# Regrouping the SBUF tile pools: the weight staging ring and the transposed activations get pools of their own, and the pools a new order

A Trainium2 kernel in Tile, reviewed for correctness before it was run.

## The reference

~~~python
import jax, jax.numpy as jnp
from jax import lax
import numpy as np
D_MODEL = 1024
BATCH = 1
SEQ = 512
DEPTH = 2
CHUNK = 64
EPS = 1e-6
ROPE_THETA = 10000.0
N_BRANCH = 3
GM_GROUPS = 4
GM_GROUP_DIM = 128
GM_WIDTH = GM_GROUPS * GM_GROUP_DIM
GM_BLOCK = 128
ATT_HEADS = 4
ATT_HEAD_DIM = 128
ATT_WIDTH = ATT_HEADS * ATT_HEAD_DIM
IDX_HEADS = 8
IDX_DIM = 64
TOPK_MAX = 256
Q_BLOCK = 128
LRU_BLOCKS = 8
LRU_BLOCK_DIM = 64
LRU_WIDTH = LRU_BLOCKS * LRU_BLOCK_DIM
LRU_CONV = 4
LRU_C = 8.0
FFN_DIM = 2816
FFN_CONV = 3
IN_SIZES = (GM_WIDTH, GM_WIDTH, ATT_WIDTH, ATT_WIDTH, ATT_WIDTH,
            IDX_HEADS * IDX_DIM, IDX_DIM, IDX_HEADS, LRU_WIDTH, LRU_WIDTH)
IN_SPLITS = tuple(int(v) for v in np.cumsum(IN_SIZES)[:-1])
D_IN = int(sum(IN_SIZES))
BRANCH_WIDTH = 512
kernel_name = 'hybrid_gmlp_dsa_rglru_convffn_block'
def rms_norm(x, g):
    xf = x.astype(jnp.float32)
    y = xf * lax.rsqrt(jnp.mean(xf * xf, axis=-1, keepdims=True) + EPS)
    return (y * g).astype(x.dtype)
def layer_norm(x, g):
    xf = x.astype(jnp.float32)
    mu = jnp.mean(xf, axis=-1, keepdims=True)
    xc = xf - mu
    var = jnp.mean(xc * xc, axis=-1, keepdims=True)
    return (xc * lax.rsqrt(var + EPS) * g).astype(x.dtype)
def rope_tables(seq, dim):
    inv = 1.0 / (ROPE_THETA ** (jnp.arange(0, dim, 2, dtype=jnp.float32) / dim))
    ang = jnp.arange(seq, dtype=jnp.float32)[:, None] * inv[None, :]
    return jnp.cos(ang), jnp.sin(ang)
def apply_rope(x, cos, sin):
    x1, x2 = jnp.split(x.astype(jnp.float32), 2, axis=-1)
    cs = cos[None, :, None, :]
    sn = sin[None, :, None, :]
    return jnp.concatenate([x1 * cs - x2 * sn, x2 * cs + x1 * sn], axis=-1).astype(x.dtype)
def causal_dwconv(x, w, b):
    kw = w.shape[0]
    y = lax.conv_general_dilated(
        x, w[:, None, :].astype(x.dtype), window_strides=(1,), padding=[(kw - 1, 0)],
        dimension_numbers=('NWC', 'WIO', 'NWC'), feature_group_count=x.shape[-1])
    return y + b
def gmlp_spatial_gate(u, v, g_v, w_s, b_s):
    bsz, seq, _ = u.shape
    v = layer_norm(v, g_v)
    nb = seq // GM_BLOCK
    v = v.reshape(bsz, nb, GM_BLOCK, GM_GROUPS, GM_GROUP_DIM)
    pos = jnp.arange(GM_BLOCK)
    mask = (pos[:, None] // CHUNK) >= (pos[None, :] // CHUNK)
    w = jnp.where(mask[None], w_s, 0.0)
    mixed = jnp.einsum('gts,bnsgc->bntgc', w, v) + b_s.T[None, None, :, :, None]
    return u * mixed.reshape(bsz, seq, GM_WIDTH)
def dsa_attention(q, k, v, qi, ki, wi, topk):
    bsz, seq = q.shape[0], q.shape[1]
    n_qb = seq // Q_BLOCK
    key_chunk = jnp.arange(seq) // CHUNK
    def one_block(i):
        start = i * Q_BLOCK
        qb = lax.dynamic_slice_in_dim(q, start, Q_BLOCK, axis=1)
        qib = lax.dynamic_slice_in_dim(qi, start, Q_BLOCK, axis=1)
        wib = lax.dynamic_slice_in_dim(wi, start, Q_BLOCK, axis=1)
        q_chunk = (start + jnp.arange(Q_BLOCK)) // CHUNK
        logits = jnp.einsum('bqhd,bsd->bqhs', qib, ki).astype(jnp.float32) * (IDX_DIM ** -0.5)
        score = jnp.einsum('bqhs,bqh->bqs', jax.nn.relu(logits),
                           wib.astype(jnp.float32)) * (IDX_HEADS ** -0.5)
        admissible = key_chunk[None, :] <= q_chunk[:, None]
        score = jnp.where(admissible[None], score, -jnp.inf)
        _, idx = lax.top_k(score, topk)
        valid = (idx // CHUNK) <= q_chunk[None, :, None]
        kg = jax.vmap(lambda kb, ib: kb[ib])(k, idx)
        vg = jax.vmap(lambda vb, ib: vb[ib])(v, idx)
        s = jnp.einsum('bqhd,bqkhd->bhqk', qb, kg).astype(jnp.float32) * (ATT_HEAD_DIM ** -0.5)
        s = jnp.where(valid[:, None], s, -jnp.inf)
        p = jax.nn.softmax(s, axis=-1).astype(v.dtype)
        o = jnp.einsum('bhqk,bqkhd->bqhd', p, vg)
        return o.reshape(bsz, Q_BLOCK, ATT_WIDTH)
    out = lax.map(one_block, jnp.arange(n_qb))
    return out.transpose(1, 0, 2, 3).reshape(bsz, seq, ATT_WIDTH)
def rg_lru_branch(xb, gate, conv_w, conv_b, w_r, b_r, w_i, b_i, lam):
    bsz, seq, _ = xb.shape
    xc = causal_dwconv(xb, conv_w, conv_b)
    xg = xc.reshape(bsz, seq, LRU_BLOCKS, LRU_BLOCK_DIM)
    r = jax.nn.sigmoid(jnp.einsum('bsnc,ncd->bsnd', xg, w_r).reshape(bsz, seq, LRU_WIDTH) + b_r)
    i = jax.nn.sigmoid(jnp.einsum('bsnc,ncd->bsnd', xg, w_i).reshape(bsz, seq, LRU_WIDTH) + b_i)
    log_a = -LRU_C * r.astype(jnp.float32) * jax.nn.softplus(-lam.astype(jnp.float32))
    a = jnp.exp(log_a)
    b = jnp.sqrt(-jnp.expm1(2.0 * log_a)) * (i * xc).astype(jnp.float32)
    def combine(left, right):
        a1, b1 = left
        a2, b2 = right
        return a1 * a2, a2 * b1 + b2
    _, h = lax.associative_scan(combine, (a, b), axis=1)
    return h.astype(xb.dtype) * jax.nn.gelu(gate)
def conv_ffn(h, w_up, conv_w, conv_b, w_down):
    z = causal_dwconv(h @ w_up, conv_w, conv_b)
    g, val = jnp.split(z, 2, axis=-1)
    return (jax.nn.silu(g) * val) @ w_down
def setup_inputs(seed: int = 0) -> dict:
    key = jax.random.key(seed)
    ks = jax.random.split(key, 32)
    f32 = jnp.float32
    def nrm(k, shape, scale):
        return scale * jax.random.normal(k, shape, f32)
    def gain(k, shape, s=0.05):
        return 1.0 + s * jax.random.normal(k, shape, f32)
    p = jax.random.uniform(ks[17], (DEPTH, LRU_WIDTH), f32, 0.9, 0.999) ** (1.0 / LRU_C)
    lam = jnp.log(p) - jnp.log1p(-p)
    return {
        'x': nrm(ks[0], (BATCH, SEQ, D_MODEL), 1.0),
        'c': nrm(ks[1], (BATCH, D_MODEL), 1.0),
        'w_mod': nrm(ks[2], (DEPTH, D_MODEL, 6 * D_MODEL), 0.5 * D_MODEL ** -0.5),
        'b_mod': nrm(ks[3], (DEPTH, 6 * D_MODEL), 0.01),
        'g_pre1': gain(ks[4], (DEPTH, D_MODEL)),
        'g_post1': gain(ks[5], (DEPTH, D_MODEL)),
        'w_in': nrm(ks[6], (DEPTH, D_MODEL, D_IN), D_MODEL ** -0.5),
        'gm_v_g': gain(ks[7], (DEPTH, GM_WIDTH)),
        'gm_w_s': nrm(ks[8], (DEPTH, GM_GROUPS, GM_BLOCK, GM_BLOCK), GM_BLOCK ** -0.5),
        'gm_b_s': gain(ks[9], (DEPTH, GM_GROUPS, GM_BLOCK), 0.1),
        'lru_conv_w': nrm(ks[10], (DEPTH, LRU_CONV, LRU_WIDTH), LRU_CONV ** -0.5),
        'lru_conv_b': nrm(ks[11], (DEPTH, LRU_WIDTH), 0.01),
        'lru_w_r': nrm(ks[12], (DEPTH, LRU_BLOCKS, LRU_BLOCK_DIM, LRU_BLOCK_DIM), LRU_BLOCK_DIM ** -0.5),
        'lru_b_r': nrm(ks[13], (DEPTH, LRU_WIDTH), 0.01),
        'lru_w_i': nrm(ks[14], (DEPTH, LRU_BLOCKS, LRU_BLOCK_DIM, LRU_BLOCK_DIM), LRU_BLOCK_DIM ** -0.5),
        'lru_b_i': nrm(ks[15], (DEPTH, LRU_WIDTH), 0.01),
        'lru_lam': lam,
        'w_branch': nrm(ks[18], (DEPTH, N_BRANCH, BRANCH_WIDTH, D_MODEL), BRANCH_WIDTH ** -0.5),
        'w_gate': nrm(ks[19], (DEPTH, D_MODEL, N_BRANCH * D_MODEL), D_MODEL ** -0.5),
        'b_gate': nrm(ks[20], (DEPTH, N_BRANCH * D_MODEL), 0.01),
        'w_o': nrm(ks[21], (DEPTH, D_MODEL, D_MODEL), D_MODEL ** -0.5),
        'g_pre2': gain(ks[22], (DEPTH, D_MODEL)),
        'g_post2': gain(ks[23], (DEPTH, D_MODEL)),
        'ffn_w_up': nrm(ks[24], (DEPTH, D_MODEL, 2 * FFN_DIM), D_MODEL ** -0.5),
        'ffn_conv_w': nrm(ks[25], (DEPTH, FFN_CONV, 2 * FFN_DIM), FFN_CONV ** -0.5),
        'ffn_conv_b': nrm(ks[26], (DEPTH, 2 * FFN_DIM), 0.01),
        'ffn_w_down': nrm(ks[27], (DEPTH, FFN_DIM, D_MODEL), FFN_DIM ** -0.5),
    }
def reference(x, c, w_mod, b_mod, g_pre1, g_post1, w_in, gm_v_g, gm_w_s, gm_b_s,
              lru_conv_w, lru_conv_b, lru_w_r, lru_b_r, lru_w_i, lru_b_i, lru_lam,
              w_branch, w_gate, b_gate, w_o, g_pre2, g_post2,
              ffn_w_up, ffn_conv_w, ffn_conv_b, ffn_w_down):
    bsz, seq, _ = x.shape
    topk = min(TOPK_MAX, seq // 4)
    cos_a, sin_a = rope_tables(seq, ATT_HEAD_DIM)
    cos_i, sin_i = rope_tables(seq, IDX_DIM)
    c_act = jax.nn.silu(c)
    for l in range(DEPTH):
        mod = c_act @ w_mod[l] + b_mod[l]
        sh1, sc1, gt1, sh2, sc2, gt2 = jnp.split(mod[:, None, :], 6, axis=-1)
        h = rms_norm(x, g_pre1[l]) * (1.0 + sc1) + sh1
        gu, gv, q, k, v, qi, ki, wi, lx, lg = jnp.split(h @ w_in[l], IN_SPLITS, axis=-1)
        y_a = gmlp_spatial_gate(jax.nn.gelu(gu), jax.nn.gelu(gv), gm_v_g[l], gm_w_s[l], gm_b_s[l])
        q = apply_rope(q.reshape(bsz, seq, ATT_HEADS, ATT_HEAD_DIM), cos_a, sin_a)
        k = apply_rope(k.reshape(bsz, seq, ATT_HEADS, ATT_HEAD_DIM), cos_a, sin_a)
        v = v.reshape(bsz, seq, ATT_HEADS, ATT_HEAD_DIM)
        qi = apply_rope(qi.reshape(bsz, seq, IDX_HEADS, IDX_DIM), cos_i, sin_i)
        ki = apply_rope(ki[:, :, None, :], cos_i, sin_i)[:, :, 0, :]
        y_b = dsa_attention(q, k, v, qi, ki, wi, topk)
        y_c = rg_lru_branch(lx, lg, lru_conv_w[l], lru_conv_b[l], lru_w_r[l], lru_b_r[l],
                            lru_w_i[l], lru_b_i[l], lru_lam[l])
        g_a, g_b, g_c = jnp.split(jax.nn.sigmoid(h @ w_gate[l] + b_gate[l]), N_BRANCH, axis=-1)
        merged = (g_a * (y_a @ w_branch[l, 0]) + g_b * (y_b @ w_branch[l, 1])
                  + g_c * (y_c @ w_branch[l, 2]))
        x = x + gt1 * rms_norm(merged @ w_o[l], g_post1[l])
        h2 = rms_norm(x, g_pre2[l]) * (1.0 + sc2) + sh2
        f = conv_ffn(h2, ffn_w_up[l], ffn_conv_w[l], ffn_conv_b[l], ffn_w_down[l])
        x = x + gt2 * rms_norm(f, g_post2[l])
    return x
_first_inputs = setup_inputs
def setup_inputs(seed=0):
    import zlib
    import numpy as np
    out = dict(_first_inputs(seed))
    spreads = {}
    factors = {'gm_v_g': 6.458,
     'gm_b_s': 2.813,
     'lru_conv_b': 5.851,
     'lru_b_r': 8.0,
     'lru_b_i': 8.0,
     'b_gate': 8.0,
     'g_post2': 2.928,
     'ffn_conv_b': 8.0}
    for name, (base, spread) in spreads.items():
        noise = np.random.default_rng([zlib.crc32(name.encode()), seed]).standard_normal(out[name].shape)
        drawn = base * np.exp(spread * noise) if base else spread * noise
        out[name] = __import__('jax').numpy.asarray(drawn.astype(out[name].dtype))
    for name, factor in factors.items():
        out[name] = (out[name] * factor).astype(out[name].dtype)
    return out
_narrow_inputs = setup_inputs
def setup_inputs(seed=0):
    out = dict(_narrow_inputs(seed))
    wider = {'gm_v_g': 3.29,
     'gm_b_s': 3.11,
     'lru_conv_b': 3.08,
     'lru_w_r': 3.78,
     'lru_b_r': 12.0,
     'lru_b_i': 12.0,
     'b_gate': 4.59}
    for name, times in wider.items():
        mean = out[name].mean()
        out[name] = (mean + times * (out[name] - mean)).astype(out[name].dtype)
    return out
_drawn_inputs = setup_inputs
def setup_inputs(seed=0):
    import zlib
    import numpy as np
    out = dict(_drawn_inputs(seed))
    spreads = {}
    factors = {'lru_b_r': 5.897}
    for name, (base, spread) in spreads.items():
        noise = np.random.default_rng([zlib.crc32(name.encode()), seed]).standard_normal(out[name].shape)
        drawn = base * np.exp(spread * noise) if base else spread * noise
        out[name] = __import__('jax').numpy.asarray(drawn.astype(out[name].dtype))
    for name, factor in factors.items():
        out[name] = (out[name] * factor).astype(out[name].dtype)
    return out
~~~

## The kernel before

This version passed the check below.

~~~python
from contextlib import ExitStack
import numpy as np
import concourse.bass as bass
import concourse.tile as tile
from concourse import mybir
from concourse._compat import with_exitstack
F32 = mybir.dt.float32
F32R = mybir.dt.float32r
I32 = mybir.dt.int32
AF = mybir.ActivationFunctionType
ALU = mybir.AluOpType
AX = mybir.AxisListType
P = 128
D = 1024
KT = D // P
SEQ = 512
TB = SEQ // P
DEPTH = 2
FFN = 2816
FT = FFN // P
EPS = 1e-6
NEG = -1.0e30
TOPK = 128
C_Q, C_K, C_V, C_QI, C_KI, C_WI, C_LX, C_LG = 1024, 1536, 2048, 2560, 3072, 3136, 3144, 3656
O_CW, O_CB, O_BR, O_BI, O_LAM, O_GV, O_BG, O_FW, O_FB, O_SH = (
    0, 16, 20, 24, 28, 32, 36, 60, 192, 236)
NCOL = 244
K_ID, K_ONE, K_M, K_CA, K_SA, K_CI, K_SI = 0, 128, 256, 257, 769, 1281, 1793
NCST = 2305
def unit_names():
    n = [("lx", j) for j in range(4)]
    n += [("qi", j) for j in range(4)] + [("ki", 0)]
    n += [("lg", j) for j in range(4)]
    n += [("gv", t) for t in range(4)] + [("gu", j) for j in range(4)]
    def branch(b):
        r = []
        for p in range(4):
            r += [("gate", b, 2 * p), ("gate", b, 2 * p + 1), ("br", b, p)]
        return r
    n += branch(2)
    n += [("v", t) for t in range(4)]
    for j in range(4):
        n += [("k", j), ("q", j)]
    n += branch(0) + branch(1)
    n += [("wo", k) for k in range(KT)]
    for j in range(FT):
        n += [("up", j), ("up", FT + j)]
    n += [("dn", k) for k in range(FT)]
    return n
UNITS = unit_names()
NU = len(UNITS)
@with_exitstack
def trunk_kernel(ctx: ExitStack, tc: tile.TileContext, x, cc, wm, wu, cp, rows, gmw, gmb, lruw, cst, out):
    nc = tc.nc
    RB = 5
    LA = 3
    NS = 39
    NST = 6
    TAIL = 4
    NHALF = 4
    one = ctx.enter_context(tc.tile_pool(name="one", bufs=1))
    wp = ctx.enter_context(tc.tile_pool(name="wp", bufs=1))
    sp = ctx.enter_context(tc.tile_pool(name="sp", bufs=1))
    pp = ctx.enter_context(tc.tile_pool(name="pp", bufs=8, space=bass.MemoryType.PSUM))
    dp = ctx.enter_context(tc.tile_pool(name="dp", bufs=1, space=bass.MemoryType.DRAM))
    ctx.enter_context(tc.manual_schedule())
    V, A_, G_, T_ = nc.vector, nc.scalar, nc.gpsimd, nc.tensor
    cnt = [0]
    def nm(s):
        cnt[0] += 1
        return f"{s}_{cnt[0]}"
    def S(dt=F32, shape=None):
        return sp.tile(shape or [P, 512], dt, tag="S", name=nm("s"), bufs=NS)
    def small(w=8, dt=F32):
        return sp.tile([P, w], dt, tag="sm", name=nm("sm"), bufs=32)
    def bank(shape=None):
        return pp.tile(shape or [P, 512], F32, tag="ps", name=nm("ps"))
    def act(o, i, f, bias=0.0, scale=1.0, acc=None):
        if acc is None:
            A_.activation(o, i, f, bias=bias, scale=scale)
        else:
            A_.activation(o, i, f, bias=bias, scale=scale, accum_out=acc)
    def copy(o, i, scale=1.0):
        A_.activation(o, i, AF.Copy, scale=scale)
    def tt(o, a, b, op, eng=None):
        (eng or V).tensor_tensor(o, a, b, op)
    def ts(o, a, s1, s2, op0, op1=None, eng=None):
        if op1 is None:
            (eng or V).tensor_scalar(o, a, s1, None, op0=op0)
        else:
            (eng or V).tensor_scalar(o, a, s1, s2, op0=op0, op1=op1)
    def stt(o, a, s, b, op0, op1):
        V.scalar_tensor_tensor(o, a, s, b, op0=op0, op1=op1)
    M, AD, SU = ALU.mult, ALU.add, ALU.subtract
    def mm(o, l, r, start, stop):
        T_.matmul(o, l, r, start=start, stop=stop)
    def mm3(o, l, r, start, stop):
        (lh, ll), (rh, rl) = l, r
        T_.matmul(o, lh, rh, start=start, stop=False)
        T_.matmul(o, lh, rl, start=False, stop=False)
        T_.matmul(o, ll, rh, start=False, stop=stop)
    class Weight:
        def __init__(self, hi, lo):
            self.hi, self.lo = hi, lo
        def __call__(self, c0, n):
            if len(self.hi) == 1:
                return self.hi[0][:, c0:c0 + n], self.lo[0][:, c0:c0 + n]
            i, c = divmod(c0, 512)
            return self.hi[i][:, c:c + n], self.lo[i][:, c:c + n]
    class Stream:
        def __init__(self):
            self.cur = 0
            self.nd = 0
            self.ncv = 0
            self.hold = None
            self.st = {}
            self.w = {}
        def dma(self, upto):
            while self.nd < min(upto, DEPTH * NU):
                t = wp.tile([P, 1024], F32, tag="wst", name=nm("wst"), bufs=NST)
                l, u = divmod(self.nd, NU)
                nc.sync.dma_start(t, wu[l, u])
                self.st[self.nd] = t
                self.nd += 1
        def conv(self, upto, eng=None):
            lim = (self.cur if self.hold is None else self.hold) + RB
            while self.ncv < min(upto, lim, DEPTH * NU):
                self.dma(self.ncv + 1)
                t = self.st.pop(self.ncv)
                h = wp.tile([P, 1024], F32R, tag="wh", name=nm("wh"), bufs=RB)
                lo = wp.tile([P, 1024], F32R, tag="wl", name=nm("wl"), bufs=RB)
                copy(h, t)
                tt(lo, t, h.bitcast(F32), SU, eng)
                self.w[self.ncv] = Weight([h], [lo])
                self.ncv += 1
                self.dma(self.ncv + 4)
        def extra(self, n):
            for _ in range(n):
                self.dma(self.ncv + 1)
                t = self.st.pop(self.ncv)
                hs, ls = [], []
                for i in range(2):
                    h, lo = S(F32R), S(F32R)
                    sl = slice(i * 512, (i + 1) * 512)
                    copy(h, t[:, sl])
                    tt(lo, t[:, sl], h.bitcast(F32), SU)
                    hs.append(h)
                    ls.append(lo)
                self.w[self.ncv] = Weight(hs, ls)
                self.ncv += 1
                self.dma(self.ncv + 4)
        def get(self, kind):
            assert UNITS[self.cur % NU][0] == kind, (UNITS[self.cur % NU], kind)
            self.conv(self.cur + 1 + LA)
            w = self.w.pop(self.cur)
            self.cur += 1
            return w
    W = Stream()
    class Bg:
        def __init__(self):
            self.tasks = []
            self.low = []
            self.every = 1
            self.slot = 0
        def add(self, gen, first=False):
            self.tasks.insert(0 if first else len(self.tasks), [gen, 0])
        def pump(self, budget):
            self.slot += 1
            if self.low and self.slot % self.every == 0:
                if next(self.low[0], None) is None:
                    self.low.pop(0)
            for t in list(self.tasks):
                if t not in self.tasks:
                    continue
                while budget > 0 and t[1] <= self.slot:
                    try:
                        c = next(t[0])
                    except StopIteration:
                        self.tasks.remove(t)
                        break
                    if c < 0:
                        t[1] = self.slot - c
                    else:
                        budget -= c
        def drain(self):
            while self.tasks or self.low:
                self.pump(100.0)
    B = Bg()
    def rsqrt(h):
        y = small(1)
        G_.tensor_tensor(y, h, mhalf, ALU.pow)
        return y
    ks = one.tile([P, NCST], F32, name="ks")
    nc.scalar.dma_start(ks[:, :K_CA], cst[:, :K_CA])
    ident = ks[:, K_ID:K_ID + P]
    ones = ks[:, K_ONE:K_ONE + P]
    onesr = one.tile([P, P], F32R, name="onesr")
    copy(onesr, ones)
    cos_a, sin_a = ks[:, K_CA:K_CA + 512], ks[:, K_SA:K_SA + 512]
    cos_i, sin_i = ks[:, K_CI:K_CI + 512], ks[:, K_SI:K_SI + 512]
    craw = one.tile([P, KT], F32, name="craw")
    nc.scalar.dma_start(craw, cc)
    cact = one.tile([P, KT], F32, name="cact")
    act(cact, craw, AF.Silu)
    epsc = one.tile([P, 1], F32, name="epsc")
    G_.memset(epsc, EPS)
    mhalf = one.tile([P, 1], F32, name="mhalf")
    G_.memset(mhalf, -0.5)
    junk = one.tile([P, 512], F32, name="junk")
    bias0 = one.tile([P, P], F32, name="bias0")
    G_.memset(bias0, 0.0)
    G_.memset(bias0[0:64, 64:128], NEG)
    xd = dp.tile([TB, P, D], F32, name="xd")
    mod = {}
    def row(t, r, half):
        src = rows[r, half * 512:(half + 1) * 512]
        nc.sync.dma_start(t, bass.AP(tensor=src.tensor, offset=src.offset, ap=[[0, P], [1, 512]]))
    def mod_row(l, v, acc, hf, o):
        kind = v % 3
        sl = slice(hf * 512, (hf + 1) * 512)
        b = S()
        row(b, l * 10 + v, hf)
        g = None
        if kind:
            g = S()
            row(g, l * 10 + 6 + (v // 3) * 2 + (kind - 1), hf)
        p = bank()
        mm(p, onesr, acc[hf][0], True, False)
        mm(p, onesr, acc[hf][1], False, True)
        if kind == 0:
            tt(o[:, sl], p, b, AD)
        else:
            if kind == 1:
                stt(b, p, 1.0, b, AD, AD)
            else:
                tt(b, p, b, AD)
            tt(o[:, sl], b, g, M, G_)
    def mod_acc(acc, t, k):
        if k == 0:
            ts(acc, t, cact[:, 0:1], None, M)
        else:
            stt(acc, t, cact[:, k:k + 1], acc, M, AD)
    def mod_task(l, v, key):
        st = {}
        def load(k):
            t = wp.tile([P, 1024], F32, tag="wst", name=nm("ms"), bufs=NST)
            nc.sync.dma_start(t, wm[l, k * P:(k + 1) * P, v * D:(v + 1) * D])
            st[k] = t
        acc = one.tile([P, 1024], F32, tag="acc", name=nm("acc"))
        load(0)
        for k in range(KT):
            if k + 1 < KT:
                load(k + 1)
            mod_acc(acc, st.pop(k), k)
            yield 1.2
        sp_ = []
        for hf in range(2):
            ah, al = S(F32R), S(F32R)
            split(ah, al, acc[:, hf * 512:(hf + 1) * 512])
            sp_.append((ah, al))
        B.add(mod_fin(l, v, key, sp_), True)
    def mod_fin(l, v, key, acc):
        yield -2
        o = one.tile([P, 1024], F32, tag="BAG"[v % 3], name=nm("mod"))
        for hf in range(2):
            mod_row(l, v, acc, hf, o)
            yield 0.7
        mod[key] = o
    hT = [None, None]
    def new_h():
        hT[0] = one.tile([P, KT, 512], F32R, tag="hh", name=nm("hh"))
        hT[1] = one.tile([P, KT, 512], F32R, tag="hl", name=nm("hl"))
    def sumsq(srcs):
        s = small(2)
        for i, a in enumerate(srcs):
            act(junk, a, AF.Square, acc=s[:, i:i + 1])
        h = small(2)
        act(h[:, 0:1], s[:, 0:1], AF.Identity, bias=epsc, scale=1.0 / D)
        act(h[:, 1:2], s[:, 1:2], AF.Identity, bias=h[:, 0:1], scale=1.0 / D)
        return rsqrt(h[:, 1:2])
    def norm_in(xs, y, s):
        xa = []
        for hf in range(2):
            t = S()
            sl = slice(hf * 512, (hf + 1) * 512)
            stt(t, xs[hf], y, mod["A", s][:, sl], M, M)
            tt(t, t, mod["B", s][:, sl], AD, G_)
            xa.append(t)
        return xa
    def norm_out(tb, xa):
        for hf in range(2):
            p = bank([P, 4, P])
            for i in range(4):
                T_.transpose(p[:, i, :], xa[hf][:, i * P:(i + 1) * P], ident)
            oh = hT[0][:, hf * 4:hf * 4 + 4, tb * P:(tb + 1) * P]
            ol = hT[1][:, hf * 4:hf * 4 + 4, tb * P:(tb + 1) * P]
            copy(oh, p)
            tt(ol, p, oh.bitcast(F32), SU)
    def hs(k, c0, n):
        return hT[0][:, k, c0:c0 + n], hT[1][:, k, c0:c0 + n]
    def cm(ps, w, c0=0, n=512):
        for k in range(KT):
            mm3(ps[:, c0:c0 + n], w(k * P, P), hs(k, c0, n), k == 0, k == KT - 1)
    carry = []
    def start_halves(kind, n):
        us = []
        for _ in range(n):
            w = W.get(kind)
            p = bank()
            cm(p, w, 0, 256)
            us.append((w, p))
        return us
    def finish_halves(us):
        for w, p in us:
            cm(p, w, 256, 256)
            carry.append(p)
    def col(kind, budget=2.0):
        if carry:
            p = carry.pop(0)
            return p
        p = bank()
        w = W.get(kind)
        cm(p, w)
        return p
    def split(o_h, o_l, src, eng=None):
        copy(o_h, src)
        tt(o_l, src, o_h.bitcast(F32), SU, eng)
    def tok_phase(kind, nk, hl_of, xs, g, s, nxt, store=None):
        ps = [[bank() for _ in range(2)] for _ in range(TB)]
        for k in range(nk - TAIL):
            a = hl_of(k)
            w = W.get(kind)
            for tb in range(TB):
                tsl = slice(tb * P, (tb + 1) * P)
                for hf in range(2):
                    mm3(ps[tb][hf], (a[0][:, tsl], a[1][:, tsl]), w(hf * 512, 512), k == 0, False)
        W.hold = W.cur
        ws = [(hl_of(k), W.get(kind)) for k in range(nk - TAIL, nk)]
        if nxt:
            W.conv(W.cur + 1)
            W.extra(NHALF - 1)
            new_h()
        og, y1, y2, xa = {}, {}, {}, {}
        def mms(tb, halves=(0, 1)):
            tsl = slice(tb * P, (tb + 1) * P)
            for hf in halves:
                for i, (a, w) in enumerate(ws):
                    mm3(ps[tb][hf], (a[0][:, tsl], a[1][:, tsl]), w(hf * 512, 512), False, i == TAIL - 1)
        def s1(tb):
            og[tb] = []
            for hf in range(2):
                t = S()
                tt(t, ps[tb][hf], g[:, hf * 512:(hf + 1) * 512], M)
                og[tb].append(t)
            y1[tb] = sumsq(ps[tb])
        def s2(tb):
            for hf in range(2):
                stt(xs[tb][hf], og[tb][hf], y1[tb], xs[tb][hf], M, AD)
                if store is not None:
                    nc.sync.dma_start(store[tb, :, hf * 512:(hf + 1) * 512], xs[tb][hf])
            del og[tb]
            if nxt:
                y2[tb] = sumsq(xs[tb])
        def s3(tb):
            xa[tb] = norm_in(xs[tb], y2[tb], s)
        def s4(tb):
            norm_out(tb, xa.pop(tb))
        for tb in range(TB):
            if nxt and tb == TB - 1:
                mms(tb, (0,))
                s4(0)
                mms(tb, (1,))
                s4(1)
            else:
                mms(tb)
            s1(tb)
            if nxt and tb >= 1:
                s3(tb - 1)
            s2(tb)
        W.hold = None
        if nxt:
            s3(TB - 1)
            us = start_halves(nxt, 2)
            s4(2)
            us += start_halves(nxt, NHALF - 2)
            s4(TB - 1)
            finish_halves(us)
    def rope(p, cs, sn):
        r = S()
        copy(r[0:64], p[64:128])
        copy(r[64:128], p[0:64])
        d = S()
        tt(d, p, cs, M)
        tt(r, r, sn, M, G_)
        tt(d, d, r, AD, G_)
        return d
    def indexer(qi, kih, wr, res):
        yield -2
        wi = one.tile([P, TB, 8], F32, tag="wi", name=nm("wi"))
        pw = bank([P, TB, 8])
        for tb in range(TB):
            T_.transpose(pw[:, tb, :], wr[0:8, tb * P:(tb + 1) * P], ident[0:8, 0:8])
        V.tensor_copy(wi, pw)
        wr = None
        yield -1
        scs = {}
        for i in (1, 2, 3):
            n = P * (i + 1)
            acc = S()
            for h in range(8):
                p = bank()
                q, k = qi[h // 2], kih[h % 2]
                mm3(p[:, :n], (q[0][:, i * P:(i + 1) * P], q[1][:, i * P:(i + 1) * P]), (k[0][:, :n], k[1][:, :n]), True, True)
                r = acc if h == 0 else S()
                act(r[:, :n], p[:, :n], AF.Relu, scale=0.125)
                w = wi[:, i, h:h + 1]
                if h == 0:
                    ts(acc[:, :n], acc[:, :n], w, None, M)
                else:
                    stt(acc[:, :n], r[:, :n], w, acc[:, :n], M, AD)
                if h % 2:
                    yield 1.2
            sc = S()
            copy(sc[:, :n], acc[:, :n], 8.0 ** -0.5)
            G_.memset(sc[0:64, n - 64:n], NEG)
            scs[i] = sc
        del qi[:], kih[:]
        q = k = None
        for i in (1, 2, 3):
            n = P * (i + 1)
            sc = scs.pop(i)
            yield 0.1
            wk = S()
            m8 = one.tile([P, TOPK], F32, tag="m8", name=nm("m8"))
            cur = sc
            for it in range(TOPK // 8):
                m = m8[:, it * 8:it * 8 + 8]
                V.max(m, cur[:, :n])
                if it < TOPK // 8 - 1:
                    V.match_replace(wk[:, :n], m, cur[:, :n], -3.0e38)
                cur = wk
                yield 1.2 * n / 512
            t = m8[:, TOPK - 1:TOPK]
            need = small(1)
            eq = S()
            gt = S()
            V.tensor_scalar(eq[:, :TOPK], m8, t, None, op0=ALU.is_equal, op1=AD, accum_out=need)
            ts(eq[:, :n], sc[:, :n], t, None, ALU.is_equal)
            ts(gt[:, :n], sc[:, :n], t, 1.0, ALU.is_gt, SU)
            V.tensor_tensor_scan(wk[:, :n], eq[:, :n], eq[:, :n], 0.0, AD, ALU.max)
            yield 1.4
            stt(wk[:, :n], wk[:, :n], need, eq[:, :n], ALU.is_le, M)
            tt(gt[:, :n], gt[:, :n], wk[:, :n], AD)
            ts(gt[:, :n], gt[:, :n], -NEG, None, M)
            res[i] = gt
            yield 1.4
    def lru(xc, lw, s84, wts, gl, res):
        rr, ii = [], []
        yield -2
        for t in range(4):
            for wi_, ob, lst in ((0, O_BR, rr), (1, O_BI, ii)):
                p = bank()
                mm(p, wts[wi_][:, t * P:(t + 1) * P], xc[t], True, True)
                o = S()
                act(o, p, AF.Sigmoid, bias=lw[:, ob + t:ob + t + 1])
                lst.append(o)
            yield 1.2
        aa = []
        for t in range(4):
            tt(ii[t], ii[t], xc[t], M, G_)
            a = S()
            act(a, rr[t], AF.Exp, scale=s84[:, t:t + 1])
            act(rr[t], rr[t], AF.Tanh, scale=s84[:, 4 + t:5 + t])
            aa.append(a)
            yield 1.2
        for t in range(4):
            V.tensor_scalar(rr[t], rr[t], 1e-34, None, op0=ALU.max)
            act(rr[t], rr[t], AF.Sqrt)
            yield 0.6
        for t in range(4):
            stt(rr[t], aa[t], 1.0, rr[t], AD, M)
            tt(ii[t], ii[t], rr[t], M)
            yield 1.2
            V.tensor_tensor_scan(xc[t], aa[t], ii[t], 0.0, M, AD)
            yield 0.6
        while len(gl) < 4:
            yield -1
        for t in range(4):
            tt(xc[t], xc[t], gl[t], M)
            yh, yl = S(F32R), S(F32R)
            split(yh, yl, xc[t], G_)
            res.append((yh, yl))
            gl[t] = None
            yield 0.6
    def softplus(lw, s84):
        lam = lw[:, O_LAM:O_LAM + 4]
        na = small(4)
        V.tensor_scalar(na, lam, -1.0, None, op0=M)
        tt(na, na, lam, ALU.min)
        e = small(4)
        act(e, na, AF.Exp)
        z = small(4)
        V.tensor_scalar(z, e, 2.0, None, op0=AD)
        V.reciprocal(z, z)
        tt(z, z, e, M)
        z2 = small(4)
        tt(z2, z, z, M)
        s = small(4)
        V.memset(s, 2.0 / 17)
        for k in (15, 13, 11, 9, 7, 5, 3, 1):
            tt(s, s, z2, M)
            V.tensor_scalar(s, s, 2.0 / k, None, op0=AD)
            yield -1
        tt(s, s, z, M)
        m = small(4)
        V.tensor_scalar(m, lam, -1.0, 0.0, op0=M, op1=ALU.max)
        tt(s, s, m, AD)
        V.tensor_scalar(s84[:, 0:4], s, -8.0, None, op0=M)
        V.tensor_scalar(s84[:, 4:8], s, 4.0, None, op0=M)
    def ln_tok(g):
        st = small(6)
        V.bn_stats(st, g)
        mv = small(2)
        V.bn_aggr(mv, st)
        h = small(1)
        V.tensor_scalar(h, mv[:, 1:2], EPS, None, op0=AD)
        y = rsqrt(h)
        ts(g, g, mv[:, 0:1], y, SU, M)
    def gmlp_mix(lw, vh, u, ws, bs, res):
        for o in vh:
            ln_tok(o)
            yield 1.2
        while len(u) < 4:
            yield -1
        yield -2
        for g in range(4):
            p = bank([P, 4, P])
            for n in range(4):
                mm(p[:, n, :], vh[n][:, g * P:(g + 1) * P], ws[:, g * P:(g + 1) * P], True, True)
            t = S(shape=[P, 4, P])
            bb = bs[:, g * P:(g + 1) * P][:, None, :].to_broadcast([P, 4, P])
            stt(t, p, lw[:, O_GV + g:O_GV + g + 1], bb, M, AD)
            t2 = t.rearrange("p a b -> p (a b)")
            tt(t2, t2, u[g], M, G_)
            res.append(t2)
            yield 0.7
    def attention(qk, at, v, bias, res):
        pairs = [(hd, i) for hd in range(4) for i in range(TB)]
        st, o = {}, {}
        def score(hd, i):
            n = P * (i + 1)
            q, k = qk[hd]
            p = bank()
            mm(p[:, :n], q[:, i * P:(i + 1) * P], k[:, :n], True, True)
            s = S()
            mx = small(1)
            V.tensor_tensor_reduce(s[:, :n], p[:, :n], bias[i][:, :n], P ** -0.5, -3.0e38, AD, ALU.max, mx)
            nmx = small(1)
            V.tensor_scalar(nmx, mx, -1.0, None, op0=M)
            sm = small(1)
            act(s[:, :n], s[:, :n], AF.Exp, bias=nmx, acc=sm)
            r = small(1)
            V.reciprocal(r, sm)
            ts(s[:, :n], s[:, :n], r, None, M, eng=G_)
            st[hd, i] = s
            if i == TB - 1:
                qk[hd] = None
        def flip(hd, i):
            s = st.pop((hd, i))
            n = P * (i + 1)
            pt = bank()
            for kb in range(i + 1):
                T_.transpose(pt[:, kb * P:(kb + 1) * P], s[:, kb * P:(kb + 1) * P], ident)
            sT = S()
            copy(sT[:, :n], pt[:, :n])
            st[hd, i] = sT
        def values(hd, i):
            sT = st.pop((hd, i))
            if i == 0:
                o[hd] = bank()
            for kb in range(i + 1):
                mm(o[hd][:, i * P:(i + 1) * P], v[kb][:, hd * P:(hd + 1) * P], sT[:, kb * P:(kb + 1) * P],
                   kb == 0, kb == i)
            if i == TB - 1:
                yh, yl = S(F32R), S(F32R)
                p = o.pop(hd)
                copy(yh, p)
                tt(yl, p, yh.bitcast(F32), SU)
                res[hd] = (yh, yl)
        for n in range(len(pairs) + 3):
            if n < len(pairs):
                hd, i = pairs[n]
                while len(qk) <= hd or B.slot < at[hd] + 3 or i not in bias:
                    yield -1
                score(hd, i)
            if 2 <= n < len(pairs) + 2:
                flip(*pairs[n - 2])
            if n >= 3:
                values(*pairs[n - 3])
            yield 1.0
            yield -1
    def mods(lst):
        for l, v, key in lst:
            yield from mod_task(l, v, key)
    par = {}
    def prepare(l):
        lw = one.tile([P, NCOL], F32, tag="lw", name=nm("lw"), bufs=2)
        nc.sync.dma_start(lw, cp[l])
        yield lw if l == 0 else -2
        bg2 = one.tile([P, 24], F32, tag="bg2", name=nm("bg2"), bufs=2)
        V.tensor_scalar(bg2, lw[:, O_BG:O_BG + 24], 0.5, None, op0=M)
        s84 = one.tile([P, 8], F32, tag="s84", name=nm("s84"), bufs=2)
        yield from softplus(lw, s84)
        par[l] = (lw, bg2, s84)
    def layer(l):
        lw, bg2, s84 = par.pop(l)
        B.low.append(mods([(l, 2, ("G", 0)), (l, 4, ("A", 1)), (l, 3, ("B", 1))]))
        B.every = 2
        lrw = [S(), S()]
        for i in range(2):
            nc.sync.dma_start(lrw[i], lruw[l, i])
        xc = []
        for t in range(4):
            p = col("lx")
            o = S()
            c = lambda tap: lw[:, O_CW + tap * 4 + t:O_CW + tap * 4 + t + 1]
            act(o, p, AF.Identity, bias=lw[:, O_CB + t:O_CB + t + 1], scale=c(3))
            for d in (1, 2, 3):
                stt(o[:, d:], p[:, :512 - d], c(3 - d), o[:, d:], M, AD)
            xc.append(o)
            B.pump(2.5)
        yc, gl = [], []
        B.add(lru(xc, lw, s84, lrw, gl, yc))
        del xc, lrw
        qi = []
        for j in range(4):
            r = rope(col("qi"), cos_i, sin_i)
            a, c = S(F32R), S(F32R)
            split(a, c, r, G_)
            qi.append((a, c))
            B.pump(2.0)
        p = col("ki")
        kr = rope(p, cos_i, sin_i)
        wr = S()
        copy(wr[0:32], p[32:64])
        kp = S(F32R), S(F32R)
        split(*kp, kr)
        k0 = S(F32R), S(F32R)
        k1 = S(F32R), S(F32R)
        for i in range(2):
            f = kp[i].bitcast(F32)
            G_.memset(k1[i].bitcast(F32), 0.0)
            act(k0[i], f, AF.Identity, scale=ks[:, K_M:K_M + 1])
            copy(k1[i][32:64], f[0:32])
            copy(k1[i][96:128], f[64:96])
        kih = [k0, k1]
        B.pump(2.0)
        bias = {0: bias0}
        idx = indexer(qi, kih, wr, bias)
        del qi, kih, kr, k0, k1, kp, wr, r, a, c
        B.add(idx)
        for t in range(4):
            p = col("lg")
            o = S()
            act(o, p, AF.Gelu_apprx_tanh)
            gl.append(o)
            B.pump(3.0)
        ws, bs = S(), S()
        nc.sync.dma_start(ws, gmw[l])
        V.memset(ws[64:128].rearrange("p (g t) -> p g t", g=4)[:, :, 0:64], 0.0)
        srcb = gmb[l]
        nc.sync.dma_start(bs, bass.AP(tensor=srcb.tensor, offset=srcb.offset, ap=[[0, P], [1, 512]]))
        def tok_units(kind):
            ps = [bank() for _ in range(TB)]
            for t in range(4):
                w = W.get(kind)
                for tb in range(TB):
                    for i in range(2):
                        k = 2 * t + i
                        mm3(ps[tb], hs(k, tb * P, P), w(i * 512, 512), k == 0, k == KT - 1)
                if t < 3:
                    B.pump(3.0)
            return ps
        vh = []
        for p in tok_units("gv"):
            o = S()
            act(o, p, AF.Gelu_apprx_tanh)
            vh.append(o)
        u, ya = [], []
        mix = gmlp_mix(lw, vh, u, ws, bs, ya)
        B.add(mix, True)
        for t in range(4):
            p = col("gu")
            o = S()
            act(o, p, AF.Gelu_apprx_tanh)
            u.append(o)
            B.pump(3.0)
        del vh, u, ws, bs
        m = [None] * 8
        mh = [None] * 8
        def branch(b, ys, first, last, budget):
            for pr in range(4):
                th = []
                for j in (2 * pr, 2 * pr + 1):
                    p = col("gate")
                    t = S()
                    act(t, p, AF.Tanh, bias=bg2[:, b * 8 + j:b * 8 + j + 1], scale=0.5)
                    th.append(t)
                    B.pump(budget)
                if callable(ys):
                    ys = ys()
                w = W.get("br")
                for i in range(2):
                    j = 2 * pr + i
                    p = bank()
                    for k in range(4):
                        mm3(p, w((i * 4 + k) * P, P), ys[k], k == 0, k == 3)
                    if first:
                        m[j] = S()
                        stt(m[j], th[i], 1.0, p, AD, M)
                    else:
                        stt(th[i], th[i], 1.0, p, AD, M)
                        tt(m[j], m[j], th[i], AD, None if last else G_)
                    if last:
                        a, c = S(F32R), S(F32R)
                        copy(a, m[j], 0.5)
                        stt(c, m[j], 0.5, a.bitcast(F32), M, SU)
                        mh[j] = (a, c)
                        m[j] = None
                B.pump(budget)
        def get_yc():
            while len(yc) < 4:
                B.pump(10.0)
            return yc
        branch(2, get_yc, True, False, 2.5)
        del yc[:]
        v = []
        for p in tok_units("v"):
            o = S()
            copy(o, p)
            v.append(o)
        yb = [None] * 4
        qk, at = [], []
        B.add(attention(qk, at, v, bias, yb), True)
        for j in range(4):
            kk = rope(col("k"), cos_a, sin_a)
            B.pump(2.0)
            qk.append((rope(col("q"), cos_a, sin_a), kk))
            at.append(B.slot)
            B.pump(2.0)
        v = kk = None
        for g in range(4):
            yh, yl = S(F32R), S(F32R)
            split(yh, yl, ya[g], G_)
            ya[g] = (yh, yl)
        branch(0, ya, False, False, 2.5)
        del ya[:]
        def get_yb():
            B.drain()
            return yb
        branch(1, get_yb, False, True, 2.5)
        B.drain()
        xs = []
        for tb in range(TB):
            xs.append([S(), S()])
            src = x if l == 0 else xd
            for hf in range(2):
                nc.sync.dma_start(xs[tb][hf], src[tb, :, hf * 512:(hf + 1) * 512])
        tok_phase("wo", KT, lambda k: mh[k], xs, mod["G", 0], 1, "up")
        del mh[:]
        if l + 1 < DEPTH:
            B.add(prepare(l + 1))
        lst = [(l, 5, ("G", 1))]
        if l + 1 < DEPTH:
            lst += [(l + 1, 1, ("A", 0)), (l + 1, 0, ("B", 0))]
        B.low.append(mods(lst))
        B.every = 1
        aj = []
        def conv3(p, j):
            o = S()
            c = lambda tap: lw[:, O_FW + tap * 44 + j:O_FW + tap * 44 + j + 1]
            act(o, p, AF.Identity, bias=lw[:, O_FB + j:O_FB + j + 1], scale=c(2))
            for d in (1, 2):
                stt(o[:, d:], p[:, :512 - d], c(2 - d), o[:, d:], M, AD)
            return o
        def act_split(k):
            yh, yl = S(F32R), S(F32R)
            split(yh, yl, aj[k])
            aj[k] = None
            return yh, yl
        pre = {}
        def hl_of(k):
            for kk in range(k, min(k + 3, FT)):
                if kk not in pre:
                    pre[kk] = act_split(kk)
            return pre.pop(k)
        for j in range(FT):
            if j == FT - 1:
                pre[0] = act_split(0)
                pre[1] = act_split(1)
            zg = conv3(col("up"), j)
            act(zg, zg, AF.Silu)
            B.pump(1.5)
            zv = conv3(col("up"), FT + j)
            tt(zg, zg, zv, M, G_)
            aj.append(zg)
            B.pump(1.5)
        B.drain()
        last = l == DEPTH - 1
        tok_phase("dn", FT, hl_of, xs, mod["G", 1], 0, None if last else "lx", out if last else xd)
    def big(tag, n):
        return wp.tile([P, 1024], F32, tag=tag, name=nm("m0"), bufs=n)
    m0 = {}
    def load0(i, v):
        for k in range(KT):
            n = i * KT + k
            t = big("wst", NST) if n < NST else big("wh", RB) if n < NST + RB else big("wl", RB)
            nc.sync.dma_start(t, wm[0, k * P:(k + 1) * P, v * D:(v + 1) * D])
            m0[v, k] = t
    xs0 = []
    for tb in range(TB):
        xs0.append([S(), S()])
        for hf in range(2):
            nc.sync.dma_start(xs0[tb][hf], x[tb, :, hf * 512:(hf + 1) * 512])
    rr0 = {}
    for r in (6, 1):
        for hf in range(2):
            rr0[r, hf] = S()
            nc.scalar.dma_start(rr0[r, hf][0:1, :], rows[r:r + 1, hf * 512:(hf + 1) * 512])
    load0(0, 1)
    prep = prepare(0)
    par0 = next(prep)
    load0(1, 0)
    ys = [sumsq(xs0[tb]) for tb in range(TB)]
    g0 = []
    for hf in range(2):
        p = bank()
        mm(p, ones[0:1, :], rr0[6, hf][0:1, :], True, True)
        g = S()
        copy(g, p)
        g0.append(g)
    for tb in range(TB):
        for hf in range(2):
            act(xs0[tb][hf], xs0[tb][hf], AF.Identity, scale=ys[tb])
    acc = one.tile([P, 1024], F32, tag="acc", name=nm("acc"))
    for k in range(KT):
        mod_acc(acc, m0.pop((1, k)), k)
    oa = one.tile([P, 1024], F32, tag="A", name=nm("mod"))
    pa = []
    for hf in range(2):
        p = bank()
        mm(p, ones[0:1, :], rr0[1, hf][0:1, :], True, False)
        pa.append(p)
    for hf in range(2):
        mm(pa[hf], ones, acc[:, hf * 512:(hf + 1) * 512], False, True)
    accb = one.tile([P, 1024], F32, tag="B", name=nm("acc"))
    for k in range(KT):
        mod_acc(accb, m0.pop((0, k)), k)
        if k in (1, 2):
            sl = slice((k - 1) * 512, k * 512)
            stt(oa[:, sl], pa[k - 1], 1.0, g0[k - 1], AD, M)
            for tb in range(TB):
                tt(xs0[tb][k - 1], xs0[tb][k - 1], oa[:, sl], M, G_ if tb < 3 else None)
    W.dma(LA)
    nc.sync.dma_start(ks[:, K_CA:], cst[:, K_CA:])
    new_h()
    hb = []
    def turn(k):
        p = bank([P, TB, P])
        hf, c = divmod(k * P, 512)
        for tb in range(TB):
            T_.transpose(p[:, tb, :], xs0[tb][hf][:, c:c + P], ident)
        hb.append(p)
    for k in range(6):
        turn(k)
    pc = [bank(), bank()]
    for k in range(KT):
        mm(pc[k > 1][:, k:k + 1], accb[:, k * P:(k + 1) * P], ones[:, 0:1], True, True)
    bc = small(8)
    for k in range(KT):
        if k in (0, 2):
            c = slice(k, 2 if k == 0 else KT)
            tt(bc[:, c], pc[k > 1][:, c], par0[:, O_SH + c.start:O_SH + c.stop], AD)
        p = hb[k].rearrange("p a b -> p (a b)")
        act(hT[0][:, k, :], p, AF.Identity, bias=bc[:, k:k + 1])
        stt(hT[1][:, k, :], p, bc[:, k:k + 1], hT[0][:, k, :].bitcast(F32), AD, SU)
        if k == 0:
            W.conv(1, G_)
        if k == 2:
            turn(6)
            turn(7)
    W.conv(LA)
    for _ in prep:
        pass
    del hb, xs0, g0, rr0, pa, pc
    for l in range(DEPTH):
        layer(l)
def lay_out(a):
    f = np.float32
    w_in, w_gate, w_br = a["w_in"], a["w_gate"], a["w_branch"]
    w_o, up, dn = a["w_o"], a["ffn_w_up"], a["ffn_w_down"]
    wu = np.zeros((DEPTH, NU, P, 1024), f)
    def tile_of(w):
        return w.reshape(KT, P, P).transpose(1, 0, 2).reshape(P, 1024)
    def pair_of(w):
        return w.reshape(2, P, 512).transpose(1, 0, 2).reshape(P, 1024)
    for l in range(DEPTH):
        wi = w_in[l]
        for i, u in enumerate(UNITS):
            k, j = u[0], u[1]
            if k in ("lx", "lg", "gu", "q", "k"):
                c0 = {"lx": C_LX, "lg": C_LG, "gu": 0, "q": C_Q, "k": C_K}[k] + j * P
                wu[l, i] = tile_of(wi[:, c0:c0 + P])
            elif k == "qi":
                w = wi[:, C_QI + j * P:C_QI + (j + 1) * P].reshape(D, 2, 2, 32).transpose(0, 2, 1, 3)
                wu[l, i] = tile_of(w.reshape(D, P))
            elif k == "ki":
                w = np.zeros((D, P), f)
                w[:, 0:32] = wi[:, C_KI:C_KI + 32]
                w[:, 32:40] = wi[:, C_WI:C_WI + 8]
                w[:, 64:96] = wi[:, C_KI + 32:C_KI + 64]
                wu[l, i] = tile_of(w)
            elif k in ("gv", "v"):
                c0 = 512 if k == "gv" else C_V
                wu[l, i] = pair_of(wi[j * 256:(j + 1) * 256, c0:c0 + 512])
            elif k == "gate":
                c0 = j * D + u[2] * P
                wu[l, i] = tile_of(w_gate[l][:, c0:c0 + P])
            elif k == "br":
                w = w_br[l, j][:, u[2] * 256:(u[2] + 1) * 256].reshape(4, P, 2, P)
                wu[l, i] = w.transpose(1, 2, 0, 3).reshape(P, 1024)
            elif k == "wo":
                wu[l, i] = w_o[l][j * P:(j + 1) * P]
            elif k == "up":
                wu[l, i] = tile_of(up[l][:, j * P:(j + 1) * P])
            elif k == "dn":
                wu[l, i] = dn[l][j * P:(j + 1) * P]
    cp = np.zeros((DEPTH, P, NCOL), f)
    def cols(v):
        return v.reshape(-1, P).T
    for l in range(DEPTH):
        c = cp[l]
        c[:, O_CW:O_CW + 16] = cols(a["lru_conv_w"][l])
        c[:, O_CB:O_CB + 4] = cols(a["lru_conv_b"][l])
        c[:, O_BR:O_BR + 4] = cols(a["lru_b_r"][l])
        c[:, O_BI:O_BI + 4] = cols(a["lru_b_i"][l])
        c[:, O_LAM:O_LAM + 4] = cols(a["lru_lam"][l])
        c[:, O_GV:O_GV + 4] = cols(a["gm_v_g"][l])
        c[:, O_BG:O_BG + 24] = cols(a["b_gate"][l])
        c[:, O_FW:O_FW + 132] = cols(a["ffn_conv_w"][l])
        c[:, O_FB:O_FB + 44] = cols(a["ffn_conv_b"][l])
        c[:, O_SH:O_SH + 8] = cols(a["b_mod"][l][:D])
    rows = np.zeros((DEPTH * 10, D), f)
    for l in range(DEPTH):
        rows[l * 10:l * 10 + 6] = a["b_mod"][l].reshape(6, D)
        for i, n in enumerate(("g_pre1", "g_post1", "g_pre2", "g_post2")):
            rows[l * 10 + 6 + i] = a[n][l]
    gmw = a["gm_w_s"].transpose(0, 3, 1, 2).reshape(DEPTH, P, 512)
    gmb = a["gm_b_s"].reshape(DEPTH, 512)
    lruw = np.zeros((DEPTH, 2, P, 4, P), f)
    for i, n in enumerate(("lru_w_r", "lru_w_i")):
        w = a[n].reshape(DEPTH, 4, 2, 64, 64)
        for e in range(2):
            lruw[:, i, e * 64:(e + 1) * 64, :, e * 64:(e + 1) * 64] = w[:, :, e].transpose(0, 2, 1, 3)
    lruw = lruw.reshape(DEPTH, 2, P, 512)
    k = np.zeros((P, NCST), f)
    k[:, K_ID:K_ID + P] = np.eye(P, dtype=f)
    k[:, K_ONE:K_ONE + P] = 1.0
    p = np.arange(P)
    k[:, K_M] = (p % 64) < 32
    for oc, os_, dim, idx in ((K_CA, K_SA, 128, p % 64), (K_CI, K_SI, 64, p % 32)):
        inv = (f(1.0) / (f(10000.0) ** (np.arange(0, dim, 2, dtype=f) / f(dim)))).astype(f)
        ang = (np.arange(SEQ, dtype=f)[:, None] * inv[None, :]).astype(f)
        cs, sn = np.cos(ang).astype(f), np.sin(ang).astype(f)
        k[:, oc:oc + SEQ] = cs.T[idx]
        k[:, os_:os_ + SEQ] = sn.T[idx] * np.where(p < 64, f(-1), f(1))[:, None]
    return {
        "x": a["x"].reshape(TB, P, D),
        "c": a["c"].reshape(KT, P).T,
        "wm": a["w_mod"],
        "wu": wu, "cp": cp, "rows": rows, "gmw": gmw, "gmb": gmb, "lruw": lruw, "cst": k,
    }
_INS = ["x", "c", "wm", "wu", "cp", "rows", "gmw", "gmb", "lruw", "cst"]
def kernel(**inputs):
    import concourse.bacc as bacc
    from concourse.bass_utils import run_bass_kernel_spmd
    laid = lay_out({n: np.asarray(v) for n, v in inputs.items()})
    nc = bacc.Bacc("TRN2", target_bir_lowering=False, num_devices=1)
    arrays, args = {}, []
    for n in _INS:
        a = np.ascontiguousarray(laid[n])
        arrays[f"in_{n}_dram"] = a
        args.append(nc.dram_tensor(f"in_{n}_dram", a.shape, mybir.dt.from_np(a.dtype), kind="ExternalInput").ap())
    args.append(nc.dram_tensor("out_0_dram", (TB, P, D), F32, kind="ExternalOutput").ap())
    with tile.TileContext(nc) as tc:
        trunk_kernel(tc, *args)
    r = run_bass_kernel_spmd(nc, [arrays], core_ids=[0])
    return r.results[0]["out_0_dram"].reshape(1, SEQ, D)
~~~

## The change

The change rearranges where the kernel's long-lived buffers sit in SBUF. The staging ring `wst` moves to a new pool `rp`. The transposed activation pair `hh`/`hl` moves from `one` to a new pool `hp`, and the scratch pool `sp` is now opened before `wp`. Tags, shapes, buffer counts and the instruction stream are meant to stay as they were, so only addresses differ.

~~~diff
--- before.py
+++ after.py
@@ -58,10 +58,12 @@
     NST = 6
     TAIL = 4
     NHALF = 4
     one = ctx.enter_context(tc.tile_pool(name="one", bufs=1))
+    rp = ctx.enter_context(tc.tile_pool(name="rp", bufs=1))
+    sp = ctx.enter_context(tc.tile_pool(name="sp", bufs=1))
     wp = ctx.enter_context(tc.tile_pool(name="wp", bufs=1))
-    sp = ctx.enter_context(tc.tile_pool(name="sp", bufs=1))
+    hp = ctx.enter_context(tc.tile_pool(name="hp", bufs=1))
     pp = ctx.enter_context(tc.tile_pool(name="pp", bufs=8, space=bass.MemoryType.PSUM))
     dp = ctx.enter_context(tc.tile_pool(name="dp", bufs=1, space=bass.MemoryType.DRAM))
     ctx.enter_context(tc.manual_schedule())
     V, A_, G_, T_ = nc.vector, nc.scalar, nc.gpsimd, nc.tensor
@@ -116,9 +118,9 @@
             self.st = {}
             self.w = {}
         def dma(self, upto):
             while self.nd < min(upto, DEPTH * NU):
-                t = wp.tile([P, 1024], F32, tag="wst", name=nm("wst"), bufs=NST)
+                t = rp.tile([P, 1024], F32, tag="wst", name=nm("wst"), bufs=NST)
                 l, u = divmod(self.nd, NU)
                 nc.sync.dma_start(t, wu[l, u])
                 self.st[self.nd] = t
                 self.nd += 1
@@ -242,9 +244,9 @@
             stt(acc, t, cact[:, k:k + 1], acc, M, AD)
     def mod_task(l, v, key):
         st = {}
         def load(k):
-            t = wp.tile([P, 1024], F32, tag="wst", name=nm("ms"), bufs=NST)
+            t = rp.tile([P, 1024], F32, tag="wst", name=nm("ms"), bufs=NST)
             nc.sync.dma_start(t, wm[l, k * P:(k + 1) * P, v * D:(v + 1) * D])
             st[k] = t
         acc = one.tile([P, 1024], F32, tag="acc", name=nm("acc"))
         load(0)
@@ -267,10 +269,10 @@
             yield 0.7
         mod[key] = o
     hT = [None, None]
     def new_h():
-        hT[0] = one.tile([P, KT, 512], F32R, tag="hh", name=nm("hh"))
-        hT[1] = one.tile([P, KT, 512], F32R, tag="hl", name=nm("hl"))
+        hT[0] = hp.tile([P, KT, 512], F32R, tag="hh", name=nm("hh"))
+        hT[1] = hp.tile([P, KT, 512], F32R, tag="hl", name=nm("hl"))
     def sumsq(srcs):
         s = small(2)
         for i, a in enumerate(srcs):
             act(junk, a, AF.Square, acc=s[:, i:i + 1])
@@ -808,9 +810,9 @@
         B.drain()
         last = l == DEPTH - 1
         tok_phase("dn", FT, hl_of, xs, mod["G", 1], 0, None if last else "lx", out if last else xd)
     def big(tag, n):
-        return wp.tile([P, 1024], F32, tag=tag, name=nm("m0"), bufs=n)
+        return (rp if tag == "wst" else wp).tile([P, 1024], F32, tag=tag, name=nm("m0"), bufs=n)
     m0 = {}
     def load0(i, v):
         for k in range(KT):
             n = i * KT + k
~~~

## The check

The check is the build for the chip, then a run in the instruction-level simulator with its race detector on. The run must end, and the outputs must be finite and agree with the reference within bounds. The ways it can end:

A. it passes
B. a data race: two accesses to the same memory (SBUF, PSUM or DRAM) that nothing orders, a PSUM bank conflict among them
C. a semaphore race: a wait that different increments can meet, or an increment or clear that is not ordered with a wait and can change what the wait sees
D. deadlock or hang: instructions wait on each other for ever, whether the build finds the cycle, the simulator stops, or the run times out
E. NaN or inf turns up in an output or on the way
F. wrong values: finite, but they differ from the reference by more than the check allows
G. a read of memory that was never written or still holds another tile's data, or an access out of bounds
H. the build refuses the kernel: no space, an operand or instruction that the hardware rules do not allow, or a check of the builder such as low-precision accumulation
I. the chip stops the program with an error

## The review, before the run

The edit emits no new instruction and drops none. What can break is the slot budget, a tag left behind in its old pool, a lifetime tied to a pool, or code that depended on an address.

**Space, bytes per partition, tiles padded to 32.**
- `one` without the activations: `ks` 9248, `onesr` 512, four small tiles 128, `junk` 2048, `bias0` 512, `acc` 4096, A/B/G 12288, `wi` 128, `m8` 512, `lw` 1984, `bg2` 192, `s84` 64. The sum is 31712.
- `hp`: 2 × 16384 = 32768.
- `rp`: 6 × 4096 = 24576.
- `wp`: 10 × 4096 = 40960.
- `sp`: 39 × 2048 + 32 × 32 = 80896.

The total is 210912, the same sum as before. The Trainium skill's SBUF page gives about 208 KiB usable, which is 212992, so about 2 KiB remains. Two more pools could only cost base alignment, and every pool size is a multiple of 32. This is the place that deserves the least trust.

**A tag split over two pools.** If one `wst` site had stayed in `wp`, a second ring of 24576 bytes would not fit.
- The sites are `Stream.dma`, `load` in `mod_task`, and `big`. The first two now say `rp.tile(... tag="wst" ... bufs=NST)`.
- `big` chooses `(rp if tag == "wst" else wp)`.
- `wh` and `wl` are used in `conv` and `big`, and both stay in `wp`.
- `hh` and `hl` are allocated only in `new_h`. `S` and `small` still use `sp`.

**Slot counts and order.**
- `load0` places loads 0–5 in `wst`, 6–10 in `wh` and 11–15 in `wl`. That is 6, 5 and 5 slots against `NST` = 6 and `RB` = 5.
- `mod_acc` makes the last read of each of these before `W.dma(LA)` and `W.conv` reuse the tags.
- Startup loads, stream loads and modulation loads still share one six-slot ring and are written in the same program order under `manual_schedule`. No new slot cycle can form.
- `hp` has `bufs=1`, which is what `one` gave `hh` and `hl`. `new_h` is still called after the last use of the old `hT` in each phase, so the release edges are the same.

**Lifetimes.** All pools enter the same `ExitStack` and close at the end of the kernel. No pool is closed early and none aliases another. `pp` still has eight banks and `dp` one tile, both untouched, so PSUM placement and the `xd` round trip are unchanged.

**Ordering.** Tile derives dependencies from tile accesses and slot releases, and neither has changed. The DMA into `wst`, the copy to `h`, the subtraction into `lo` and the matmul reads keep the same edges. The kernel has no hand-written semaphores.

**Address dependence.** An overrun that used to land in a harmless neighbour would now land elsewhere, so the slices were checked.
- `K_SI + 512` = 2305 = `NCST`.
- `O_SH + 8` = 244 = `NCOL`.
- `Weight` with two halves uses `divmod(c0, 512)`. In `lx` every request is 128 wide at a multiple of 128, so none crosses a half.
- The shifted convolution slices `o[:, d:]` and `p[:, :512 - d]` stay inside their tiles.
- The hand-built access patterns `[[0, P], [1, 512]]` are on DRAM sources.
- Partition starts come from the slices and are unchanged, so operand quadrants are too.
- Tiles start at multiples of 32 bytes, which covers 4-byte element alignment for F32 and F32R.

**Uninitialised reads.** `wr` is written on partitions 0–31 and read on 0–7. `k1` is fully zeroed before its partial copies. Neither relies on leftover bytes.

**Names.** `rp` and `hp` do not collide with another local; `sp_` in `mod_task` is a different name from `sp`. The pools are bound before the closures that use them.

**Numerics.** The operations, order and dtypes are the same.

Chances: A 95%, B 1%, C 0.3%, D 0.8%, E 0.3%, F 0.5%, G 0.6%, H 1.3%, I 0.2%.

Forecast: A

## The result

The version passed the check. It also gave the right result on a Trainium2 chip.

## Which parts matter

Each of these was run through the same check:

- the change without its part at lines 120 to 120 (from `t = wp.tile([P, 1024], F32, tag="wst", name=nm("wst"), bufs=NST)`) of the kernel before: was refused by the build ("ValueError: Not enough space for pool "hp" with 32 kb per partition, max_allocated=0 in MemoryType.SB. There was 9.875 kb per partition left /   Pool allocated at kernel.py:65 /   line 998, in kernel: trunk_kernel(tc, *args)")
- the change without its part at lines 246 to 246 (from `t = wp.tile([P, 1024], F32, tag="wst", name=nm("ms"), bufs=NST)`) of the kernel before: was refused by the build ("ValueError: Not enough space for pool "hp" with 32 kb per partition, max_allocated=0 in MemoryType.SB. There was 9.875 kb per partition left /   Pool allocated at kernel.py:65 /   line 998, in kernel: trunk_kernel(tc, *args)")

## Why

The version passed the check and gave the right result on a Trainium2 chip. The edit only changes which pool some tiles come from and the order in which pools are opened. No instruction line differs, so the places at risk are the space budget, tags with several allocation sites, and lifetimes.

**The `wst` tag.** Three sites allocate it: `Stream.dma`, `load` in `mod_task`, and `big`. All three now draw from `rp`, so one ring of `NST = 6` tiles of 4096 bytes exists, 24 KiB in all. A tag's slots belong to its pool, so a single site left in `wp` makes a second full ring there.

The two runs with a part left out decide this. With either the `Stream.dma` site or the `mod_task` site back in `wp`, the build refused with "Not enough space for pool "hp" with 32 kb per partition". The message adds "There was 9.875 kb per partition left". The complaint names `hp`, the last SBUF pool opened, although the excess sits in `wp`.

**The budget.** `hp` holds `hh` and `hl`, each `[P, KT, 512]` in F32R, which is 16 KiB per partition, 32 KiB together. Without the duplicate ring, 9.875 + 24 = 33.875 KiB are free when `hp` is placed, so it fits with 1.875 KiB to spare. By the count of tiles, the kernel before needed the same total. A second ring of that size would not fit, and neither would one more 2 KiB `S` slot.

**The third site.** `big` picks `(rp if tag == "wst" else wp)`, so `wh` and `wl` stay with `conv`, which allocates both from `wp`. A plain `wp` there should duplicate the ring in the same way; not run. Sending all three tags to `rp` would instead duplicate `wh` and `wl`; not run.

**Slot turnover.** `load0` places loads 0–5 in `wst`, 6–10 in `wh` and 11–15 in `wl`, exactly 6, 5 and 5 slots. `m0.pop` hands each tile to `mod_acc` and drops it before `W.dma(LA)` asks for `wst` again. This sequence is the same as before.

**`hh` and `hl`.** `hp` is opened with `bufs=1`, as `one` was. In `tok_phase`, `new_h()` comes after the projections that read the old pair; the operands there come from `hl_of` and `W.get`, not `hT`. The new tiles take their slots at the first write, in `norm_out` (at startup, the `act` into `hT[0]`), so the old pair's readers come earlier in code order. Had only one of the two lines in `new_h` moved, the sum would be the same and the build should still fit; not run.

**Lifetimes and addresses.** Every pool is entered on the same `ExitStack`, so none closes while another's tiles are in use. Start partitions come from slices such as `bias0[0:64, 64:128]` and do not depend on pool order.

**What the evidence does not settle.** No run isolates the new order of `sp` and `wp`, the `hp` move or the `big` line. Both arrangements, the one before and this one, passed the check; whether the order of pools matters to speed is not shown.

## On a chip

The chip run shown gave the right result, so correctness on that run is not left open. A simulator pass alone need not vouch for chip state, such as PSUM accumulation bits left by an earlier kernel, which the Trainium skill's PSUM page says persist. Nothing shown says whether the new layout changes the kernel's speed.

## The review in hindsight

The forecast was right, and the step that decided it was the pair of checks on space and on split tags. The review wrote: "If one `wst` site had stayed in `wp`, a second ring of 24576 bytes would not fit." It then listed all three sites and confirmed that each had moved. Both runs with a part left out failed in just that way, at the build and for space.

Its margin was slightly optimistic. Its figures predict 212992 − 210912 = 2080 bytes spare, while the tool's 9.875 kb plus the 24 KiB ring less 32 KiB gives 1920. The 160 bytes are not accounted for by anything shown, and they do not change the verdict. The safer argument, which the review also gave, is that the sum equals that of a version that had already built.

One statement had no line behind it: "`new_h` is still called after the last use of the old `hT` in each phase". It holds, because `tok_phase` reads its operands through `hl_of` and writes the new pair first in `norm_out`.

## What to carry to other kernels

When a tag moves to another pool, list every site that allocates that tag, helpers that choose the pool by argument included. A site left behind creates a second full ring of `bufs` slots rather than sharing the first. Compare that ring's size with the space left: here 24 KiB against under 2 KiB spare turned one missed line into a refused build. The pool named in the refusal is the one that no longer fits, which may not be the pool holding the duplicate.
